# Two transformer layers with forgetting, latent and sliding-window attention branches

A Trainium2 kernel in raw Bass, and a series of changes to it. Each change is traced through the code, then its result is given.

The kernel runs `DEPTH` = 2 layers in a hardware loop on each engine, over a residual `h` that stays in SBUF. Weight blocks arrive in chunks of `BLK` = 8 in the order of `PLAN`; GpSimd takes part in splitting each chunk into a high and a low part, and the PE takes blocks in the order of `steps`. Matmul outputs go to four PSUM tiles `ps`, of which three hold projections and scores and `ps[3]` holds the sums of squares. ScalarE makes squares, a first guess of the inverse root and the high parts; VectorE refines the guess in `newton`, scales by `rstd` and writes queries, keys, values and low parts. Counting semaphores such as `qkv`, `tmd`, `free`, `krd` and `xld` order the engines, and VectorE also waits on its own increments where it reuses a buffer.

## The inputs

The reference program's inputs, by name, type and shape:

~~~text
x: float32 [1, 512, 1024]
meta_tokens: float32 [16, 1024]
norm1_g: float32 [2, 1024]
w_in: float32 [2, 1024, 5800]
fox_forget_b: float32 [2, 8]
fox_q_g: float32 [2, 64]
fox_k_g: float32 [2, 64]
mla_q_a_g: float32 [2, 256]
mla_w_q_up: float32 [2, 256, 768]
mla_kv_a_g: float32 [2, 128]
mla_w_kv_up: float32 [2, 128, 1024]
mla_q_g: float32 [2, 96]
mla_k_g: float32 [2, 96]
swa_q_g: float32 [2, 64]
swa_k_g: float32 [2, 64]
swa_sinks: float32 [2, 8]
w_branch: float32 [2, 3, 512, 1024]
w_o: float32 [2, 1024, 1024]
norm2_g: float32 [2, 1024]
ffn_w_up: float32 [2, 1024, 5632]
ffn_conv_w: float32 [2, 3, 5632]
ffn_conv_b: float32 [2, 5632]
ffn_w_down: float32 [2, 2816, 1024]
~~~

## The kernel

This version passes the check below. Parts that the changes do not touch are left out, as marked.

~~~python
import concourse.bass as bass
import numpy as np
from concourse import mybir
F32 = mybir.dt.float32
F32R = mybir.dt.float32r
ALU = mybir.AluOpType
ACT = mybir.ActivationFunctionType
AX = mybir.AxisListType
P = 128
D = 1024
DEPTH = 2
SEQ = 512
META = 16
T = META + SEQ
TH = T // 2
KD = D // P
HEADS = 8
HD = 64
ROPE = 32
MQ = HD + ROPE
D_FF = 2816
FT = D_FF // P
EPS = 1e-6
NEG = -1.0e30
BRANCH_TILES = HEADS * HD // P
QTILES = 1 + SEQ // P
FOX, MLA, SWA = range(3)
BLK = 8
CW = BLK * P
RAW, SPLIT = 2, 4
OFF = np.cumsum([0, 512, 512, 512, 8, 256, 128, 32, 512, 128, 128])
O_FQ, O_FK, O_FV, O_FF, O_CQ, O_CKV, O_KR, O_SQ, O_SK, O_SV, O_GATE = (int(v) for v in OFF)
PC_N1, PC_N2 = 0, 8
PC_FQ, PC_FK, PC_QA, PC_KVA, PC_MQ, PC_MK, PC_SQ, PC_SK, PC_FB = 16, 17, 18, 20, 21, 22, 23, 24, 25
PC_SINK = 26
PC_CW = 34
PC_CB = PC_CW + 3 * 2 * FT
PC_ALL = PC_CB + 2 * FT
CC_ID, CC_ONE, CC_PAIR, CC_MASK, CC_CS, CC_ALL = 0, 128, 256, 384, 512, 512 + T
DW = META + 2 * P
DIST_AT = [0, META]
for _b in range(2, QTILES + 1):
    DIST_AT.append(DIST_AT[-1] + (META + P if _b == 2 else DW))
SQUARED = {"fq": P, "fk": P, "sq": P, "sk": P, "cq": P, "ckv": P, "mq": MQ, "mk": HD}
MEAN_OF = {"fq": HD, "fk": HD, "sq": HD, "sk": HD, "cq": 2 * P, "ckv": P, "mq": MQ, "mk": MQ}
FILL_SPAN = 0.7
SP_CQ = KD
SP_MERGED = SP_CQ + 3
SP_NORM2 = SP_MERGED + KD
SP_FFN = SP_NORM2 + KD
def stream_plan():
    b = []
    def tile(what, rows, m):
        b.extend((what, k, m) for k in range(rows))
    pad = [("pad", 0, 0)]
    b += [("ff", k, 0) for k in range(4)] + pad * 4 + [("ff", k, 0) for k in range(4, 8)] + pad * 4
    b += [("fv", k, m) for k in range(KD) for m in range(4)]
    for m in range(4):
        tile("fq", KD, m)
    for m in range(4):
        tile("fk", KD, m)
    for m in range(2):
        tile("cq", KD, m)
    tile("ckv", KD, 0)
    tile("kr", KD, 0)
    b += [("mv", 0, m) for m in range(4)]
    for h in range(HEADS):
        tile("mq", 2, h)
    for h in range(HEADS):
        tile("mk", 1, h)
    b += pad * 4
    gb = {}
    for br in (FOX, MLA, SWA):
        gb[br] = []
        for d in range(KD):
            gb[br] += [(f"g{br}", k, d) for k in range(KD)] + [(f"y{br}", k, d) for k in range(BRANCH_TILES)]
    n_mla = len(b)
    b += gb[FOX]
    b += [("sv", k, 0) for k in range(KD)]
    for m in range(4):
        tile("sq", KD, m)
    tile("sk", KD, 0)
    b += gb[MLA] + gb[SWA]
# ... lines 84 to 93 left out
PLAN = stream_plan()
CHUNKS = len(PLAN) // BLK
def alibi_tables():
    i = np.arange(P)[:, None]
    out = []
    for b in range(1, QTILES):
# ... lines 100 to 106 left out
        if b == 1:
            band = band[:, P:]
        out.append(np.concatenate([meta, band], axis=1))
    m = np.arange(META)
    dm = np.zeros((P, META))
# ... lines 112 to 128 left out
class Signal:
    def __init__(self, nc, name, counts, before=0):
        self.sem = nc.alloc_semaphore(name)
        self.name, self.n = name, 0
        self.before = before
        self.per_layer = counts.get(name, 10 ** 5)
    def inc(self, ins, by=1):
        ins.then_inc(self.sem, by)
        self.n += by
        return self.n
    def skip(self, n):
        self.n += n
    def wait(self, eng, layer, n):
        eng.wait_ge(self.sem, layer * self.per_layer + (n + self.before))
class Unit:
    def __init__(self, i, br, b, h):
        self.i, self.br, self.b, self.h = i, br, b, h
        self.nq = P
        self.q0 = 0 if b == 0 else META + (b - 1) * P
        self.end = META if b == 0 else self.q0 + P
        if br == SWA and b > 2:
            self.ranges = [(0, META, 0), (self.q0 - P, 2 * P, META)]
            self.nk = DW
            tiles = [(0, 0), (b - 1, META), (b, META + P)]
        else:
            self.nk = self.end
            self.ranges = [(0, self.nk, 0)] if self.nk <= 512 else [(0, TH, 0), (TH, TH, TH)]
            tiles = [(t, 0 if t == 0 else META + (t - 1) * P) for t in range(b + 1)]
        self.base = 512 - TH if self.nk > 512 else 0
        n = len(tiles)
        cut = n if n <= 4 else 3
        self.parts = [tiles[:cut]] + ([tiles[cut:]] if cut < n else [])
        self.part_ids = []
def schedule():
# ... lines 163 to 168 left out
    def gemm(kind, m=0, stat=False):
# ... lines 170 to 174 left out
        if kind in SQUARED:
            ring = "k" if kind == "mk" else "a"
            mine = squares["mine"].setdefault(ring, [])
            t["sqn"], t["par"] = squares["n"], len(mine) % 2
            squares["n"] += 1
            mine.append(t)
            t["prev"] = mine[-3] if len(mine) > 2 else None
        return t
    def attention(br, fillers):
        us = []
        for b in range(QTILES - 1, -1, -1):
            for h in range(HEADS):
                u = Unit(len(units), br, b, h)
                units.append(u)
                us.append(u)
        fill = list(fillers)
        pending = []
        weights = [0.0]
        for u in us:
            weights.append(weights[-1] + 0.5 + u.nk / 264)
        done = 0
        steps.append(("S", us[0]))
        for j, u in enumerate(us):
            if j + 1 < len(us):
                steps.append(("S", us[j + 1]))
            want = min(len(fill), int(len(fill) * weights[j + 1] / weights[-1] / FILL_SPAN + 1e-9))
            for p in range(len(u.parts)):
                u.part_ids.append(parts["n"])
                parts["n"] += 1
                steps.append(("T", u, p))
                if done < want:
                    steps.append(("gemm", gemm(*fill[done])))
                    done += 1
                steps.append(("PV", u, p))
            while done < want:
                steps.append(("gemm", gemm(*fill[done])))
                done += 1
            if u.h == HEADS - 1:
                steps.append(("O", u))
                pending.append(u)
                while pending and done == len(fill):
                    steps.append(("OT", pending.pop(0)))
        assert not pending
        steps.append(("end", br))
    def project(kinds):
        late = []
        for t in kinds:
            if t["kind"] == "mv":
                while late:
                    steps.append(("stat", late.pop(0)))
            steps.append(("gemm", t))
            if late:
                steps.append(("stat", late.pop(0)))
            if t["stat"] is not None:
                late.append(t)
        for t in late:
            steps.append(("stat", t))
    def gate_branch(br):
        out = []
        for d in range(KD):
            out += [("g", (br, d)), ("y", (br, d))]
        return out
    project([gemm("ff"), gemm("fv")] + [gemm("fq", m, True) for m in range(4)]
            + [gemm("fk", m, True) for m in range(4)])
    attention(FOX, [])
    a = [gemm("cq", 0), gemm("cq", 1, True), gemm("ckv", 0, True), gemm("kr")]
    a[1]["tiles"], a[2]["tiles"] = a[0:2], a[2:3]
    a += [gemm("mv")]
# ... lines 243 to 247 left out
    for t in gate_branch(SWA):
        steps.append(("gemm", gemm(*t)))
    steps.append(("merged", None))
    inside = False
    ring = 0
    for s in steps:
# ... lines 254 to 258 left out
        elif s[0] == "gemm":
            t = s[1]
            if t["kind"] in ("fv", "mv", "sv"):
                t["slot"] = (0, 1, 2)
            elif inside:
                t["slot"] = (2,)
            else:
                t["slot"] = (ring % 3,)
                ring += 1
    last = {}
    for s in steps:
        if s[0] == "gemm":
            t = s[1]
            t["after"] = sorted({last[x] for x in t["slot"] if x in last})
            for x in t["slot"]:
                last[x] = t["g"]
    order = {"free": 0, "qkv": 0, "tmd": KD, "sgd": 0, "gmd": 0}
    freed = {}
    def frees(t, name, by=1):
        order[name] += by
        freed[t["g"]] = (name, order[name])
    for s in steps:
        if s[0] == "gemm":
            t = s[1]
            if t["kind"] in ("ff", "kr"):
                frees(t, "free")
            elif t["kind"] in ("fv", "mv", "sv"):
                frees(t, "qkv")
            elif t["kind"] == "g":
                frees(t, "sgd")
            elif t["kind"] == "y":
                frees(t, "gmd")
        elif s[0] == "stat":
            t = s[1]
            if t["kind"] == "mq":
                frees(t, "free")
                order["qkv"] += 1
            elif t["kind"] in ("cq", "ckv"):
                for x in t["tiles"]:
                    frees(x, "tmd")
            else:
                frees(t, "qkv")
    for s in steps:
        if s[0] == "gemm":
            s[1]["after"] = [freed[g] for g in s[1]["after"]]
    n_free = order["free"]
    return steps, units, tiles["n"], stats["n"], n_free
def build(nc, W, H, PRM, CST, DIST, OUT, counts):
    steps, units, n_tiles, n_stats, n_free = schedule()
    at = [(nc.sbuf_base + 63) // 64 * 64]
    def sb(name, shape, dt=F32, offset=None):
        size = int(np.prod(shape[1:])) * 4
        if offset is None:
            offset = at[0]
            at[0] += (size + 31) // 32 * 32
        t = nc.alloc_sbuf_tensor_at(name, shape, dt, offset=offset)
        return t
    h = sb("h", [P, KD, T])
    xh = sb("xh", [P, KD, T], F32R)
    xl = sb("xl", [P, KD, T], F32R)
    raw = sb("raw", [P, RAW, CW])
    wh = [sb(f"wh{i}", [P, CW], F32R) for i in range(SPLIT)]
    wl = [sb(f"wl{i}", [P, CW], F32R) for i in range(SPLIT)]
    attn_at = at[0]
    qt = sb("qt", [P, HEADS, T])
    kt = sb("kt", [P, HEADS, T])
# ... lines 325 to 345 left out
    al = sb("al", [P, FT, T], F32R)
    at[0] = max(at[0], end_attn)
    tmp_at = at[0]
    sq = sb("sq", [P, 2, T])
# ... lines 350 to 359 left out
    am = sb("am", [P, 2, T])
    at[0] = max(at[0], end_tmp)
    ssum = sb("ssum", [P, T])
    hsq = sq
# ... lines 364 to 378 left out
    ps = [nc.alloc_psum_tensor(f"ps{i}", [P, 1024], F32) for i in range(4)]
# ... lines 380 to 384 left out
    CENTRE = 512 - TH
    def full(slot):
        return ps[slot][:, CENTRE:CENTRE + T]
    def half(slot, j):
        return ps[slot][:, CENTRE + j * TH:CENTRE + (j + 1) * TH]
    def value_bank(tt):
        return ps[tt // 2][:, (tt % 2) * 512:(tt % 2) * 512 + 512]
    def S(name, before=0):
        s = Signal(nc, name, counts, before)
        signals.append(s)
        return s
    signals = []
    s_cst = nc.alloc_semaphore("constants_loaded")
    s_hin = nc.alloc_semaphore("input_loaded")
    s_prm = nc.alloc_semaphore("params_loaded")
    s_out = nc.alloc_semaphore("output_stored")
    s_raw = [nc.alloc_semaphore(f"chunk_loaded{i}") for i in range(RAW)]
    s_hi = nc.alloc_semaphore("chunk_high_part")
    s_w = nc.alloc_semaphore("chunk_split")
    s_start = nc.alloc_semaphore("chunk_started")
    s_ini = nc.alloc_semaphore("eps_set")
    s_dist = nc.alloc_semaphore("distances_loaded")
# ... lines 407 to 414 left out
    hup = S("residual_updated", KD)
    tmd = S("fp32_ready")
    thd = S("high_part_ready")
    xld = S("low_part_ready")
# ... lines 419 to 433 left out
    f4 = S("decay_rows_placed")
    krd = S("rope_key_squared")
    qkv = S("qkv_written")
    sgd = S("gate_ready")
    gmd = S("gate_used")
# ... lines 439 to 442 left out
    WO_TILES = KD
    UP_TILES = 2 * FT
# ... lines 445 to 448 left out
    for u in units:
        if u.h == 0:
            groups.append((u.br, u.b))
        group_of[(u.br, u.b)] = len(groups) - 1
    per_branch = QTILES
    qkv_end = {}
    n = 0
    for s in steps:
        if s[0] == "gemm" and s[1]["kind"] in ("fq", "fk", "fv", "mq", "mk", "mv", "sq", "sk", "sv"):
            n += 1
        if s[0] == "end":
            qkv_end[s[1]] = n
    parts_end = {}
    for u in units:
        parts_end[u.br] = max(parts_end.get(u.br, 0), max(u.part_ids) + 1)
    stat_norm = (0, n_stats)
    split_norm = (0, SP_NORM2)
    last_y, stat_of = {}, {}
    for s in steps:
        if s[0] == "stat":
            for x in s[1].get("tiles", [s[1]]):
                stat_of[x["g"]] = s[1]["stat"]
    for s in steps:
        if s[0] == "gemm" and s[1]["kind"] == "y":
            last_y[s[1]["m"][0]] = s[1]["g"]
    by_name = {"free": free, "qkv": qkv, "tmd": tmd, "sgd": sgd, "gmd": gmd}
    def tile_of(t, i):
        if isinstance(i, int):
            return t[:, i, :]
        return t[:, bass.ds(i, 1), :].rearrange("p a t -> p (a t)")
    block = nc.Block()
    with block as blk:
        @blk.sync
        def _(sp):
            def load(n, s):
                sp.dma_start(raw[:, s, :], W[n, :, :]).then_inc(s_raw[s], 16)
# ... lines 485 to 499 left out
            def split(n, s):
                r = s % RAW
                nc.gpsimd.tensor_copy(wh[s][:, :], raw[:, r, :]).then_inc(s_hi, 1)
                pool.wait_ge(s_hi, n + 1)
                nc.gpsimd.tensor_tensor(wl[s][:, :], raw[:, r, :], wh[s][:, :].bitcast(F32),
                                        ALU.subtract).then_inc(s_w, 1)
# ... lines 506 to 516 left out
        def _(act):
            def link(l, ins):
                ca.wait(act, l, ca.inc(ins))
            def split_high(l, count, out, in_):
                tmd.wait(act, l, count)
                thd.inc(nc.scalar.activation(out, in_, ACT.Copy))
            def rsqrt_guess(l, rows, n, stat):
                st.wait(act, l, stat + 1)
                if stat > 1:
                    rsd.wait(act, l, stat - 1)
                s_ = stat % 2
                link(l, nc.scalar.activation(y0[0:rows, s_, :], full(3)[0:rows, :], ACT.Ln,
                                             scale=1.0 / n, bias=gts[0:rows, 2:3]))
                nc.scalar.activation(ms[0:rows, s_, :], full(3)[0:rows, :], ACT.Identity,
                                     scale=1.0 / n, bias=gts[0:rows, 2:3])
                y0d.inc(nc.scalar.activation(y0[0:rows, s_, :], y0[0:rows, s_, :], ACT.Exp, scale=-0.5))
# ... lines 533 to 540 left out
                def norm_input(which):
                    rsqrt_guess(l, P, D, stat_norm[which])
                    for k in range(KD):
                        split_high(l, split_norm[which] + k + 1, xh[:, k, :], tmp[:, k % 2, :])
# ... lines 545 to 621 left out
                def square_residual(base, i, par):
                    hup.wait(act, l, i + (base + 1))
                    ssd.wait(act, l, i + (base - 1))
                    hsd.inc(nc.scalar.activation(hsq[:, par, :], tile_of(h, i), ACT.Square))
# ... lines 626 to 651 left out
        def _(pe):
            pe.wait_ge(s_cst, 16)
            with pe.Fori(0, DEPTH) as l:
                cur = {"b": 0}
                def block_at(c, i, chunk_no):
                    if i == 0:
                        pe.wait_ge(s_w, chunk_no + 1)
                        cur["fresh"] = True
                    a = i * P
                    return wh[c][:, a:a + P], wl[c][:, a:a + P]
                def issued(ins):
                    if cur.get("fresh"):
                        ins.then_inc(s_start, 1)
                        cur["fresh"] = False
                def take():
                    b = cur["b"]
                    cur["b"] += 1
                    c = b // BLK
                    return block_at(c % SPLIT, b % BLK, l * CHUNKS + c)
                def take_padded():
                    if cur["b"] % BLK == BLK // 2:
                        cur["b"] += BLK // 2
                    return take()
# ... lines 675 to 687 left out
                def tok(tt):
                    return slice(0, P) if tt == 0 else slice(META + (tt - 1) * P, META + tt * P)
# ... lines 690 to 707 left out
                def xk(t):
                    return lambda k: t[:, k, :]
                def stat(rhs, lhs, rows, first=True, last=True):
                    for j in range(2):
                        ins = nc.tensor.matmul(half(3, j), lhs[0:rows, :], rhs[0:rows, j * TH:(j + 1) * TH],
                                               start=first, stop=last)
                    return ins
                def norm_stat(which):
                    ssd.wait(pe, l, KD * which)
                    st.inc(stat(ssum, ones, P))
                last_bank3 = {"v": None}
                def bank3_free():
                    if last_bank3["v"]:
                        last_bank3["v"][0].wait(pe, l, last_bank3["v"][1])
                norm_stat(0)
                def x_ready(base):
                    seen = set()
                    def get(t):
                        def f(k):
                            if k not in seen:
                                seen.add(k)
                                xld.wait(pe, l, base + k + 1)
                            return t[:, k, :]
                        return f
                    return get
                norm_x = x_ready(split_norm[0])
                for s in steps:
                    if s[0] == "gemm":
                        t = s[1]
                        kind = t["kind"]
                        for name, count in t["after"]:
                            by_name[name].wait(pe, l, count)
                        slot = t["slot"][0]
                        if kind == "ff":
                            mm.inc(rows_out(slot, take_padded, norm_x(xh), norm_x(xl), KD))
                            cur["b"] += BLK // 2
                        elif kind in ("fq", "fk", "cq", "ckv", "kr", "sq", "sk", "g"):
                            mm.inc(rows_out(slot, take, xk(xh), xk(xl), KD))
                        elif kind == "mq":
# ... lines 747 to 749 left out
                        elif kind == "mk":
# ... lines 751 to 753 left out
                            if t["m"] == HEADS - 1:
                                cur["b"] += 4
                        elif kind in ("fv", "sv"):
                            mm.inc(tokens_out(xk(xh), xk(xl), KD, 512 if kind == "fv" else P))
                        elif kind == "mv":
                            xld.wait(pe, l, SP_CQ + 3)
# ... lines 760 to 764 left out
                    elif s[0] == "stat":
# ... lines 766 to 769 left out
                        sqd.wait(pe, l, t["sqn"] + 1)
                        if kind == "cq":
                            stat(sq[:, 1 - t["par"], :], ones, P, True, False)
                            st.inc(stat(sq[:, t["par"], :], ones, P, False, True))
                        elif kind == "mk":
                            st.inc(stat(ksq[:, t["par"], :], ones, MQ))
                        elif kind == "mq":
                            st.inc(stat(sq[:, t["par"], :], ones, MQ))
                        elif kind == "ckv":
                            st.inc(stat(sq[:, t["par"], :], ones, P))
                        else:
                            st.inc(stat(sq[:, t["par"], :], pair, P))
                    elif s[0] == "S":
                        u = s[1]
                        if u.h == 0 and u.b == QTILES - 1:
                            qkv.wait(pe, l, qkv_end[u.br])
                            if u.br == FOX:
                                f4.wait(pe, l, 32)
                        if u.i >= 2:
                            pd.wait(pe, l, u.i - 1)
                        rows = {FOX: HD + 2, MLA: P, SWA: HD}[u.br]
                        kh = u.h // 4 if u.br == SWA else u.h
                        for k0, kn, col in u.ranges:
                            ins = nc.tensor.matmul(ps[u.i % 2][0:u.nq, u.base + col:u.base + col + kn],
# ... lines 794 to 807 left out
                    elif s[0] == "PV":
# ... lines 809 to 812 left out
                        if p == 0 and u.h == 0 and gi > 0:
                            ond.wait(pe, l, gi)
                        vh = u.h // 4 if u.br == SWA else u.h
                        for j, (kt_i, col) in enumerate(u.parts[p]):
                            kn = META if kt_i == 0 else P
                            first = p == 0 and j == 0
                            final = p == len(u.parts) - 1 and j == len(u.parts[p]) - 1
# ... lines 820 to 833 left out
                    elif s[0] == "end":
                        pd.wait(pe, l, max(u.i for u in units if u.br == s[1]) + 1)
                        old.wait(pe, l, QTILES * (s[1] + 1))
                c0 = cur["b"] // BLK
                assert cur["b"] % BLK == 0
                def loop_tile(n, c, first_chunk, slot, x_hi, x_lo, nk, start_chunk):
                    pos = {"b": 0}
                    def blocks():
                        b = pos["b"]
                        pos["b"] += 1
                        cc = c + b // BLK
                        return block_at(cc % SPLIT, b % BLK, n + (start_chunk + cc))
                    return rows_out(slot, blocks, x_hi, x_lo, nk)
# ... lines 847 to 875 left out
        def _(dve):
            def link(l, ins):
                cd.wait(dve, l, cd.inc(ins))
            nc.vector.memset(gts[:, 2:3], EPS).then_inc(s_ini, 1)
            dve.wait_ge(s_hin, 16 * (KD // 4))
            dve.sem_inc(hup.sem, KD)
            for k in range(KD):
                dve.wait_ge(hsd.sem, k + 1)
                if k == 0:
                    nc.vector.tensor_copy(ssum[:, :], hsq[:, 0, :]).then_inc(ssd.sem, 1)
                else:
                    dve.wait_ge(ssd.sem, k)
                    nc.vector.tensor_tensor(ssum[:, :], ssum[:, :], hsq[:, k % 2, :], ALU.add).then_inc(ssd.sem, 1)
            dve.wait_ge(s_cst, 16)
            with dve.Fori(0, DEPTH) as l:
                rstd_used = []
                def newton(stat):
                    y0d.wait(dve, l, stat + 1)
                    s_ = stat % 2
                    link(l, nc.vector.scalar_tensor_tensor(out=na[:, :], in0=y0[:, s_, :], scalar=-0.5,
                                                           in1=y0[:, s_, :], op0=ALU.mult, op1=ALU.mult))
                    link(l, nc.vector.tensor_tensor(na[:, :], na[:, :], ms[:, s_, :], ALU.mult))
                    for used in rstd_used:
                        used.wait(dve, l, used.n)
                    rstd_used.clear()
                    rsd.wait(dve, l, rsd.inc(nc.vector.scalar_tensor_tensor(
                        out=rstd[:, :], in0=na[:, :], scalar=1.5, in1=y0[:, s_, :],
                        op0=ALU.add, op1=ALU.mult)))
                def low(out, hi, tile):
                    thd.wait(dve, l, xld.n + 1)
                    return xld.inc(nc.vector.tensor_tensor(out, tile, hi.bitcast(F32), ALU.subtract))
                def norm_input(which):
                    y0d.wait(dve, l, stat_norm[which] + 1)
                    nc.vector.memset(ssum[:, :], 0.0)
                    newton(stat_norm[which])
                    rstd_used.append(tmd)
                    assert tmd.n == split_norm[which]
                    pc = PC_N1 if which == 0 else PC_N2
                    def scale(k):
                        if k >= 2:
                            xld.wait(dve, l, split_norm[which] + k - 1)
                        tmd.inc(nc.vector.scalar_tensor_tensor(
                            out=tmp[:, k % 2, :], in0=h[:, k, :], scalar=prm[:, pc + k:pc + k + 1],
                            in1=rstd[:, :], op0=ALU.mult, op1=ALU.mult))
                    scale(0)
                    for k in range(KD):
                        if k + 1 < KD:
                            scale(k + 1)
                        low(xl[:, k, :], xh[:, k, :], tmp[:, k % 2, :])
                dve.wait_ge(s_prm, l * 16 + 16)
                dve.wait_ge(s_ini, 1)
                nc.vector.tensor_scalar(gts[:, 0:1], prm[:, PC_FQ:PC_FQ + 1], HD ** -0.5, None, ALU.mult)
                nc.vector.tensor_scalar(gts[:, 1:2], prm[:, PC_SQ:PC_SQ + 1], HD ** -0.5, None, ALU.mult)
                link(l, nc.vector.tensor_scalar(nsink[:, :], prm[:, PC_SINK:PC_SINK + HEADS], -1.0, None, ALU.mult))
                norm_input(0)
                for s in steps:
                    if s[0] == "stat":
                        t = s[1]
                        kind = t["kind"]
                        src = full(t["slot"][0])
                        newton(t["stat"])
                        rstd_used.append(tmd if kind in ("cq", "ckv") else qkv)
                        if kind in ("fq", "fk", "sq", "sk"):
                            dst = qt if kind in ("fq", "sq") else kt
                            g = {"fq": gts[:, 0:1], "sq": gts[:, 1:2], "fk": prm[:, PC_FK:PC_FK + 1],
                                 "sk": prm[:, PC_SK:PC_SK + 1]}[kind]
                            for e in range(2):
                                r = slice(e * HD, (e + 1) * HD)
                                ins = nc.vector.scalar_tensor_tensor(
                                    out=dst[0:HD, 2 * t["m"] + e, :], in0=src[r, :], scalar=g[r, :],
                                    in1=rstd[r, :], op0=ALU.mult, op1=ALU.mult)
                            qkv.inc(ins)
                        elif kind == "cq":
                            for k in range(2):
                                t_ = t["tiles"][k]
                                tmd.inc(nc.vector.scalar_tensor_tensor(
                                    out=tmp[:, k, :], in0=full(t_["slot"][0]),
                                    scalar=prm[:, PC_QA + k:PC_QA + k + 1], in1=rstd[:, :],
                                    op0=ALU.mult, op1=ALU.mult))
                            for k in range(2):
                                low(latl[:, k, :], lath[:, k, :], tmp[:, k, :])
                        elif kind == "ckv":
                            xld.wait(dve, l, xld.n)
                            tmd.inc(nc.vector.scalar_tensor_tensor(
                                out=tmp[:, 0, :], in0=src, scalar=prm[:, PC_KVA:PC_KVA + 1], in1=rstd[:, :],
                                op0=ALU.mult, op1=ALU.mult))
                            low(latl[:, 2, :], lath[:, 2, :], tmp[:, 0, :])
                        elif kind == "mq":
                            free.wait(dve, l, free.inc(nc.vector.tensor_tensor(tmp[:, t["m"] % 2, :], src, gq[:, :],
                                                                               ALU.mult)))
                            qkv.inc(nc.vector.tensor_tensor(qt[:, t["m"], :], tmp[:, t["m"] % 2, :], rstd[:, :],
                                                            ALU.mult))
                        elif kind == "mk":
                            nc.vector.tensor_tensor(kt[HD:P, t["m"], :], krr[HD:P, :], rstd[HD:P, :], ALU.mult)
                            qkv.inc(nc.vector.scalar_tensor_tensor(
                                out=kt[0:HD, t["m"], :], in0=src[0:HD, :], scalar=prm[0:HD, PC_MK:PC_MK + 1],
                                in1=rstd[0:HD, :], op0=ALU.mult, op1=ALU.mult))
                    elif s[0] == "gemm":
                        t = s[1]
                        kind = t["kind"]
                        src = full(t["slot"][0])
                        if kind == "ff":
                            mm.wait(dve, l, t["g"] + 1)
                            free.inc(nc.vector.tensor_scalar(fz[0:8, :], src[0:8, :], prm[0:8, PC_FB:PC_FB + 1], None,
                                                             ALU.add))
                            free.wait(dve, l, free.n)
                            f1.inc(nc.vector.tensor_scalar(fm[0:8, :], fz[0:8, :], 0.0, None, ALU.min))
                            f2.wait(dve, l, 1)
                            f1.wait(dve, l, 1)
                            link(l, nc.vector.tensor_tensor(fs[0:8, :], fm[0:8, :], fl[0:8, :], ALU.subtract))
                            link(l, nc.vector.tensor_tensor_scan(ld[0:8, :], cs[0:8, :], fs[0:8, :], 0.0,
                                                                 ALU.mult, ALU.add))
                            link(l, nc.vector.tensor_scalar(nld[0:8, :], ld[0:8, :], -1.0, None, ALU.mult))
                            nc.vector.memset(qt[HD:HD + 2, :, :], 1.0)
                            f3.inc(nc.vector.memset(kt[HD:HD + 2, :, :], 1.0))
                        elif kind in ("fv", "mv", "sv"):
                            width = P if kind == "sv" else HEADS * HD
                            mm.wait(dve, l, t["g"] + 1)
                            for tt in range(QTILES):
                                rows = META if tt == 0 else P
                                ins = nc.vector.tensor_copy(v[0:rows, tt, 0:width], value_bank(tt)[0:rows, 0:width])
                            qkv.inc(ins)
                        elif kind == "kr":
                            mm.wait(dve, l, t["g"] + 1)
                            gk = tmp[:, 1, :]
                            xld.wait(dve, l, xld.n)
                            nc.vector.tensor_scalar(gq[:, :], cs, prm[:, PC_MQ:PC_MQ + 1], MQ ** -0.5,
                                                    ALU.mult, ALU.mult)
                            link(l, nc.vector.tensor_scalar(gk, cs, prm[:, PC_MK:PC_MK + 1], None, ALU.mult))
                            t1, t2 = na, rstd
                            krd.wait(dve, l, 2)
                            nc.vector.tensor_tensor(t1[HD:MQ, :], src[HD:MQ, :], gk[HD:MQ, :], ALU.mult)
                            link(l, nc.vector.tensor_tensor(t2[HD:MQ, :], src[MQ:P, :], gk[MQ:P, :], ALU.mult))
                            nc.vector.tensor_tensor(krr[HD:MQ, :], t1[HD:MQ, :], t2[HD:MQ, :], ALU.add)
                            free.wait(dve, l, free.inc(nc.vector.tensor_tensor(krr[MQ:P, :], t1[HD:MQ, :],
                                                                               t2[HD:MQ, :], ALU.add)))
                        elif kind == "y":
                            br, d = t["m"]
                            mm.wait(dve, l, t["g"] + 1)
                            sgd.wait(dve, l, gmd.n + 1)
                            gate = gsb[:, gmd.n % 2, :]
                            dst = merged[:, d, :] if br == FOX else tmp[:, d % 2, :]
                            gmd.inc(nc.vector.scalar_tensor_tensor(out=dst, in0=gate, scalar=1.0, in1=src,
                                                                   op0=ALU.add, op1=ALU.mult))
                            if br != FOX:
                                gmd.wait(dve, l, gmd.n)
                                ins = nc.vector.tensor_tensor(merged[:, d, :], merged[:, d, :], tmp[:, d % 2, :],
                                                              ALU.add)
                                if br == MLA:
                                    link(l, ins)
                                else:
                                    tmd.inc(ins)
                    elif s[0] == "end":
                        pvd.wait(dve, l, parts_end[s[1]])
                    elif s[0] == "merged":
                        for k in range(KD):
                            low(xl[:, k, :], xh[:, k, :], merged[:, k, :])
                    elif s[0] == "S":
# ... lines 1034 to 1039 left out
                        if u.br == SWA:
                            if u.b == QTILES - 1 and u.h == 0:
                                dve.wait_ge(s_dist, l * 16 + 16)
                            link(l, nc.vector.scalar_tensor_tensor(
                                out=sc, in0=dist[0:u.nq, DIST_AT[u.b]:DIST_AT[u.b + 1]], scalar=-(2.0 ** -(u.h + 1)), in1=sc, op0=ALU.mult, op1=ALU.add))
                            link(l, nc.vector.tensor_reduce(nraw[0:u.nq, gi % 2, u.h:u.h + 1], sc, AX.X, ALU.max,
                                                            negate=True))
                            mxd.inc(nc.vector.tensor_tensor(nmax[0:u.nq, gi % 2, u.h:u.h + 1],
                                                            nraw[0:u.nq, gi % 2, u.h:u.h + 1],
                                                            nsink[0:u.nq, u.h:u.h + 1], ALU.min))
                        else:
                            w = u.end - u.q0
                            dg = sc[:, u.nk - w:u.nk]
                            link(l, nc.vector.tensor_tensor(dg, dg, mask[:, 0:w], ALU.add))
                            mxd.inc(nc.vector.tensor_reduce(nmax[0:u.nq, gi % 2, u.h:u.h + 1], sc, AX.X, ALU.max,
                                                            negate=True))
                    elif s[0] == "O":
# ... lines 1057 to 1082 left out
                def residual(base_g, base, i, slot, scale):
                    mm.wait(dve, l, i + (base_g + 1))
                    hup.inc(nc.vector.scalar_tensor_tensor(out=tile_of(h, i), in0=full(slot), scalar=scale,
                                                           in1=tile_of(h, i), op0=ALU.mult, op1=ALU.add))
                    hsd.wait(dve, l, i + (base + 1))
                    ssd.wait(dve, l, i + base)
                    ssd.inc(nc.vector.tensor_tensor(ssum[:, :], ssum[:, :], hsq[:, slot % 2, :], ALU.add))
# ... lines 1090 to 1094 left out
                norm_input(1)
                tm0, x0 = tmd.n, xld.n
                assert tm0 == SP_FFN and x0 == SP_FFN, (tm0, x0)
                with dve.Fori(0, FT - 1, 2) as f:
                    for j in range(2):
# ... lines 1100 to 1113 left out
                        sid.wait(dve, l, f + (j + 1))
                        tmd.inc(nc.vector.tensor_tensor(am[:, j, :], si[:, j, :], cv[:, j, :], ALU.mult))
                        tmd.wait(dve, l, f + (tm0 + j + 1))
                        thd.wait(dve, l, f + (x0 + j + 1))
                        xld.inc(nc.vector.tensor_tensor(tile_of(al, f + j), am[:, j, :],
                                                        tile_of(ah, f + j).bitcast(F32), ALU.subtract))
                for s_, n_ in ((cd, 4), (free, 4), (tmd, 2), (xld, 2)):
                    s_.skip(n_ * (FT // 2 - 1))
                with dve.Fori(0, KD - 3, 4) as m:
# ... lines 1123 to 1127 left out
def pack_weights(inp):
    zero = np.zeros((P, P), np.float32)
    half = ROPE // 2
    def block(l, what, k, m):
        w_in = inp["w_in"][l]
        r = slice(k * P, (k + 1) * P)
        at = {"fq": O_FQ, "fk": O_FK, "fv": O_FV, "cq": O_CQ, "ckv": O_CKV, "sq": O_SQ, "sk": O_SK, "sv": O_SV}
        if what == "pad":
            return zero
# ... lines 1137 to 1168 left out
    W = np.zeros((DEPTH * CHUNKS, P, CW), np.float32)
# ... lines 1170 to 1176 left out
    def cols(x, n):
        return x.reshape(n, P).T
# ... lines 1179 to 1197 left out
def kernel(**inputs):
# ... lines 1199 to 1209 left out
    def program(counts):
        nc = bacc.Bacc("TRN2", target_bir_lowering=False, num_devices=1, dynamic_dma_scratch_size=2048)
        args = [nc.dram_tensor(n, a.shape, F32, kind="ExternalInput").ap() for n, a in arrays.items()]
        args.append(nc.dram_tensor("out", (P, KD, SEQ), F32, kind="ExternalOutput").ap())
        return nc, build(nc, *args, counts)
# ... lines 1215 to 1221 left out
~~~

## The check

Each version is built for the chip and then run in the instruction-level simulator with its race detector on. The run must end, and the outputs must be finite and agree with the reference within bounds. A version can fail by a data race (a PSUM bank conflict among them), a semaphore race, a deadlock, NaN or inf, wrong values, a read of memory that it has not written, or a refusal by the build. The simulator fills memory that was never written with NaN and refuses most reads of bytes that still belong to an earlier tile.

## Change 1, to the kernel above

~~~diff
--- before.py
+++ after.py
@@ -300,7 +300,10 @@
                 frees(t, "qkv")
     for s in steps:
         if s[0] == "gemm":
-            s[1]["after"] = [freed[g] for g in s[1]["after"]]
+            latest = {}
+            for name, count in (freed[g] for g in s[1]["after"]):
+                latest[name] = max(count, latest.get(name, 0))
+            s[1]["after"] = list(latest.items())
     n_free = order["free"]
     return steps, units, tiles["n"], stats["n"], n_free
 def build(nc, W, H, PRM, CST, DIST, OUT, counts):
@@ -895,9 +898,6 @@
                     link(l, nc.vector.scalar_tensor_tensor(out=na[:, :], in0=y0[:, s_, :], scalar=-0.5,
                                                            in1=y0[:, s_, :], op0=ALU.mult, op1=ALU.mult))
                     link(l, nc.vector.tensor_tensor(na[:, :], na[:, :], ms[:, s_, :], ALU.mult))
-                    for used in rstd_used:
-                        used.wait(dve, l, used.n)
-                    rstd_used.clear()
                     rsd.wait(dve, l, rsd.inc(nc.vector.scalar_tensor_tensor(
                         out=rstd[:, :], in0=na[:, :], scalar=1.5, in1=y0[:, s_, :],
                         op0=ALU.add, op1=ALU.mult)))
~~~

The change keeps only the highest count per semaphore in each GEMM's `after` list and removes from `newton` the loop that waits on `rstd_used`. Two things are to be checked: whether one wait per semaphore on its highest count covers every earlier release of the PSUM slots, and whether every earlier read of `rstd` has finished when `newton` overwrites it.

Each entry of an `after` list is a semaphore name and a count, and the PE runs `by_name[name].wait(pe, l, count)`, which is a `wait_ge`. Counts in `order` only rise: from `KD` = 8, the two "cq" tiles get `tmd` 9 and 10 and "ckv" gets 11. A list with `tmd` 10 and `tmd` 11 becomes `tmd` 11, and a semaphore at 11 has passed 10. Different names keep one entry each, so every release is still waited for.

All printed readers of `rstd` are `nc.vector` instructions: `scale`, the "stat" kinds and the `krr` sums. Before `newton` writes `rstd` it issues two writes of `na`, and `link` waits for each to complete. They stand behind the readers in a queue that is strict FIFO. The Trainium skill, "VectorE: DVE Perf Modes", states that one intervening Vector instruction removes even a stale read after a write; here two completed ones separate the old reads from the overwrite.

Verdict: it passes the check.

Result: the version passed the check.

## Change 2, to the kernel above

This one passes the check and is taken as given; a later change starts from it.

~~~diff
--- before.py
+++ after.py
@@ -961,6 +961,8 @@
                                 op0=ALU.mult, op1=ALU.mult))
                             low(latl[:, 2, :], lath[:, 2, :], tmp[:, 0, :])
                         elif kind == "mq":
+                            if t["m"] >= 2:
+                                qkv.wait(dve, l, qkv.n - 1)
                             free.wait(dve, l, free.inc(nc.vector.tensor_tensor(tmp[:, t["m"] % 2, :], src, gq[:, :],
                                                                                ALU.mult)))
                             qkv.inc(nc.vector.tensor_tensor(qt[:, t["m"], :], tmp[:, t["m"] % 2, :], rstd[:, :],
@@ -1007,6 +1009,7 @@
                             nc.vector.tensor_tensor(t1[HD:MQ, :], src[HD:MQ, :], gk[HD:MQ, :], ALU.mult)
                             link(l, nc.vector.tensor_tensor(t2[HD:MQ, :], src[MQ:P, :], gk[MQ:P, :], ALU.mult))
                             nc.vector.tensor_tensor(krr[HD:MQ, :], t1[HD:MQ, :], t2[HD:MQ, :], ALU.add)
+                            krd.wait(dve, l, 2)
                             free.wait(dve, l, free.inc(nc.vector.tensor_tensor(krr[MQ:P, :], t1[HD:MQ, :],
                                                                                t2[HD:MQ, :], ALU.add)))
                         elif kind == "y":
~~~

## Change 3, on top of change 1

~~~diff
--- before.py
+++ after.py
@@ -898,6 +898,9 @@
                     link(l, nc.vector.scalar_tensor_tensor(out=na[:, :], in0=y0[:, s_, :], scalar=-0.5,
                                                            in1=y0[:, s_, :], op0=ALU.mult, op1=ALU.mult))
                     link(l, nc.vector.tensor_tensor(na[:, :], na[:, :], ms[:, s_, :], ALU.mult))
+                    for used in rstd_used:
+                        used.wait(dve, l, used.n)
+                    rstd_used.clear()
                     rsd.wait(dve, l, rsd.inc(nc.vector.scalar_tensor_tensor(
                         out=rstd[:, :], in0=na[:, :], scalar=1.5, in1=y0[:, s_, :],
                         op0=ALU.add, op1=ALU.mult)))
@@ -961,6 +964,8 @@
                                 op0=ALU.mult, op1=ALU.mult))
                             low(latl[:, 2, :], lath[:, 2, :], tmp[:, 0, :])
                         elif kind == "mq":
+                            if t["m"] >= 2:
+                                qkv.wait(dve, l, qkv.n - 1)
                             free.wait(dve, l, free.inc(nc.vector.tensor_tensor(tmp[:, t["m"] % 2, :], src, gq[:, :],
                                                                                ALU.mult)))
                             qkv.inc(nc.vector.tensor_tensor(qt[:, t["m"], :], tmp[:, t["m"] % 2, :], rstd[:, :],
~~~

The change puts the `rstd_used` wait loop back into `newton` and adds a `qkv` wait before the "mq" write to `tmp` from the third head on. Two things are to be checked: whether `qkv.n - 1` is a count already issued that covers the last read of that `tmp` half, and whether the loop's waits cover every reader of `rstd` before its overwrite.

`qkv` counts one "fv", four "fq", four "fk" and one "mv" before the first "mq", so head `m` moves it from 10 + m to 11 + m. The added line waits for `qkv.n - 1` = 9 + m. Head `m - 2` set that value with the `qkv.inc` on its multiply into `qt`, the last reader of `tmp[:, t["m"] % 2, :]`. The increment precedes the wait in the same queue, so the wait both covers the read and can be met.

`rstd_used` gets `tmd` in `norm_input` and for "cq" and "ckv", and `qkv` for the other kinds. `used.n` is taken when the loop runs, so the first "fq" tile waits for `tmd` 8, after all eight `scale` reads. "fq", "fk", "sq", "sk" and "mk" read `rstd` twice and increment on the second read; the first stands ahead of it in VectorE's strict FIFO queue. "kr" uses `rstd` as `t2`, and its last read ends with `free.wait(dve, l, free.inc(`. Within a layer every reader is covered by a wait ahead of the overwrite in `newton`; the `scale` reads in `norm_input(1)` are closed by the `thd` waits in `low`.

Verdict: it passes the check.

Result: the version passed the check.

## Change 4, on top of change 3

~~~diff
--- before.py
+++ after.py
@@ -937,7 +937,6 @@
                         kind = t["kind"]
                         src = full(t["slot"][0])
                         newton(t["stat"])
-                        rstd_used.append(tmd if kind in ("cq", "ckv") else qkv)
                         if kind in ("fq", "fk", "sq", "sk"):
                             dst = qt if kind in ("fq", "sq") else kt
                             g = {"fq": gts[:, 0:1], "sq": gts[:, 1:2], "fk": prm[:, PC_FK:PC_FK + 1],
@@ -964,8 +963,6 @@
                                 op0=ALU.mult, op1=ALU.mult))
                             low(latl[:, 2, :], lath[:, 2, :], tmp[:, 0, :])
                         elif kind == "mq":
-                            if t["m"] >= 2:
-                                qkv.wait(dve, l, qkv.n - 1)
                             free.wait(dve, l, free.inc(nc.vector.tensor_tensor(tmp[:, t["m"] % 2, :], src, gq[:, :],
                                                                                ALU.mult)))
                             qkv.inc(nc.vector.tensor_tensor(qt[:, t["m"], :], tmp[:, t["m"] % 2, :], rstd[:, :],
~~~

The change stops recording `tmd` or `qkv` in `rstd_used` at each "stat" step and drops the `qkv` wait before the "mq" write to `tmp`. Two things are to be checked: whether the previous tile's reads of `rstd` have finished when `newton` overwrites it, and whether the multiply two heads earlier has finished reading its `tmp` half when "mq" rewrites it.

The printed readers of `rstd` at "stat" steps are all `nc.vector` instructions, and so is its writer in `newton`. Between a tile's last read and the next overwrite in `newton` stand two writes of `na`, and `link` holds the queue until each has completed. VectorE's queue is strict FIFO, and the Trainium skill, "VectorE: DVE Perf Modes", counts one intervening Vector instruction as enough even for reading a fresh result. With two completed ones in between, the previous tile has consumed `rstd` before it changes.

Head `m - 2` reads its `tmp` half in the multiply into `qt`. Behind it stand head `m - 1`'s `newton`, with two `link` waits and `rsd.wait(dve, l, rsd.inc(`, then its write of the other half under `free.wait(dve, l, free.inc(`, then its own multiply. Head `m` runs `newton` once more, with three more waited instructions, and only then writes `tmp[:, t["m"] % 2, :]`. Seven later instructions have completed on the same in-order queue, so the read is over.

Verdict: it passes the check.

Result: the version passed the check.

## Change 5, on top of change 2

~~~diff
--- before.py
+++ after.py
@@ -1005,7 +1005,6 @@
                                                     ALU.mult, ALU.mult)
                             link(l, nc.vector.tensor_scalar(gk, cs, prm[:, PC_MK:PC_MK + 1], None, ALU.mult))
                             t1, t2 = na, rstd
-                            krd.wait(dve, l, 2)
                             nc.vector.tensor_tensor(t1[HD:MQ, :], src[HD:MQ, :], gk[HD:MQ, :], ALU.mult)
                             link(l, nc.vector.tensor_tensor(t2[HD:MQ, :], src[MQ:P, :], gk[MQ:P, :], ALU.mult))
                             nc.vector.tensor_tensor(krr[HD:MQ, :], t1[HD:MQ, :], t2[HD:MQ, :], ALU.add)
~~~

The change removes the `krd` wait ahead of the "kr" products and keeps the one before the last write to `krr`. Two things are to be checked: whether the accesses that `krd` counts may safely overlap the products into `t1` and `t2` and the first `krr` write, and whether the `free` increment still follows both accesses that `krd` counts.

`krd` is "rope_key_squared". "mk" squares `SQUARED["mk"]` = 64 rows, while its statistic sums `MQ` = 96 rows of `ksq[:, t["par"], :]`; the two counted squares supply rows 64 to 95 of both halves. They read the "kr" output in PSUM, and only ScalarE can be that reader: PE and GpSimd cannot read PSUM, and VectorE is the waiter. The product into `t1` reads `src[HD:MQ, :]`, the same rows and columns. Ahead of it VectorE waits on `mm`, on its own `xld` and on its own chain through `link`; none of these counts the squares.

Rows 64 to 95 are one 32-partition quadrant. The Trainium skill, "PSUM — Partial Sum Buffer", forbids two engines in one bank and quadrant at the same time, reads against reads included, and reports wrong data on the chip.

The `free` increment still follows both squares, because the kept wait stands before it. That wait comes only after both products and the first `krr` sum have been issued, so the first product and a Square read one PSUM bank unordered.

Verdict: it fails with a data race.

Result: the version failed with a data race.

~~~text
PsumBankConflict: PSUM bank conflict (core 0): DVE READ(ps0) and the earlier Activation READ(ps0) both use PSUM bank 0, partitions 64-95, and nothing orders them: the earlier instruction is Activation instruction #160 and engine DVE is only synchronized with Activation instructions through #158. Two engines may not access one 2048-byte PSUM bank within the same 32-partition quadrant at the same time, reads included and whether or not their bytes overlap (here partitions 64-95 on Activation and 64-95 on DVE): the bank is one single-ported RAM per partition and the hardware does not arbitrate. On trn2 the NEFF runs to completion and NRT reports TRAINIUM_NC_ERROR_TYPE_PSUM_COLLISION (NRT_EXEC_COMPLETED_WITH_ERR, code 1004), a colliding read can return corrupted data and a colliding Activation or DVE write is mostly dropped; measured for every pairing of a PE write, an Activation read or write and a DVE read or write in one block, clean across quadrants and across banks. Order the two with a semaphore wait, or put them on different banks. (neuron-cc's scheduler fences such pairs, in a pass concourse does not run; Tile serializes the accesses to each PSUM bank.)
[cut]
~~~

## Change 6, on top of change 3

~~~diff
--- before.py
+++ after.py
@@ -54,11 +54,11 @@
         b.extend((what, k, m) for k in range(rows))
     pad = [("pad", 0, 0)]
     b += [("ff", k, 0) for k in range(4)] + pad * 4 + [("ff", k, 0) for k in range(4, 8)] + pad * 4
-    b += [("fv", k, m) for k in range(KD) for m in range(4)]
     for m in range(4):
         tile("fq", KD, m)
     for m in range(4):
         tile("fk", KD, m)
+    b += [("fv", k, m) for k in range(KD) for m in range(4)]
     for m in range(2):
         tile("cq", KD, m)
     tile("ckv", KD, 0)
@@ -964,8 +964,6 @@
                                 op0=ALU.mult, op1=ALU.mult))
                             low(latl[:, 2, :], lath[:, 2, :], tmp[:, 0, :])
                         elif kind == "mq":
-                            if t["m"] >= 2:
-                                qkv.wait(dve, l, qkv.n - 1)
                             free.wait(dve, l, free.inc(nc.vector.tensor_tensor(tmp[:, t["m"] % 2, :], src, gq[:, :],
                                                                                ALU.mult)))
                             qkv.inc(nc.vector.tensor_tensor(qt[:, t["m"], :], tmp[:, t["m"] % 2, :], rstd[:, :],
~~~

The change moves the "fv" weight blocks behind the "fq" and "fk" blocks in `stream_plan` and drops the `qkv` wait before the "mq" write to `tmp`. Two things are to be checked: whether the waits in `newton` cover the read of that `tmp` half two heads earlier, and whether the block order in `PLAN` equals the order in which `take` consumes blocks.

An "mq" step still runs `rstd_used.append(tmd if kind in ("cq", "ckv") else qkv)`, so from head 1 on head `m`'s `newton` waits for `qkv.n`. With ten increments before head 0 that value is 10 + m, and the multiply of head `m - 2`, the reader of the `tmp` half, set 9 + m. The remaining loop covers it.

`take` uses `cur["b"]` in the order of `steps`, and `schedule` still calls `project([gemm("ff"), gemm("fv")]`, followed by "fq" and "fk". "ff" with its padding uses blocks 0 to 15. The GEMM "fv" then takes `KD` × 4 = 32 blocks, 16 to 47, which `PLAN` now fills with "fq". The four "fq" tiles take 48 to 79, now "fk", and the four "fk" tiles take 80 to 111, now "fv".

The lengths add up to the same 96 blocks, so "cq" starts at 112 as it should, and every chunk count and semaphore still matches. Values, queries and keys of the `FOX` branch are each multiplied with another matrix's weights, and the outputs come out finite but wrong.

Verdict: it gives wrong values.

Result: the version gave wrong values.

~~~text
output 0 (1, 512, 1024): relative error 5.749e-01 (under 2e-2 is asked for); farthest at (0, 13, 925): -7.670289039611816 for 1.8610687255859375
~~~

## Change 7, on top of change 3

~~~diff
--- before.py
+++ after.py
@@ -911,7 +911,6 @@
                     y0d.wait(dve, l, stat_norm[which] + 1)
                     nc.vector.memset(ssum[:, :], 0.0)
                     newton(stat_norm[which])
-                    rstd_used.append(tmd)
                     assert tmd.n == split_norm[which]
                     pc = PC_N1 if which == 0 else PC_N2
                     def scale(k):
@@ -964,8 +963,6 @@
                                 op0=ALU.mult, op1=ALU.mult))
                             low(latl[:, 2, :], lath[:, 2, :], tmp[:, 0, :])
                         elif kind == "mq":
-                            if t["m"] >= 2:
-                                qkv.wait(dve, l, qkv.n - 1)
                             free.wait(dve, l, free.inc(nc.vector.tensor_tensor(tmp[:, t["m"] % 2, :], src, gq[:, :],
                                                                                ALU.mult)))
                             qkv.inc(nc.vector.tensor_tensor(qt[:, t["m"], :], tmp[:, t["m"] % 2, :], rstd[:, :],
~~~

The change stops `norm_input` from recording `tmd` in `rstd_used` and drops the `qkv` wait before the "mq" write to `tmp`. Two things are to be checked: whether all `scale` reads of `rstd` have finished when the next writer of `rstd` runs, and whether the read of the `tmp` half two heads earlier has finished when "mq" rewrites it.

`scale` increments `tmd` once per read of `rstd`, eight times in `norm_input(0)`. For k = 7, `low` runs `thd.wait(dve, l, xld.n + 1)` with `xld.n` = 7, so VectorE waits for `thd` 8. ScalarE raises `thd` to 8 in `split_high`, after `tmd.wait(act, l, count)` with count `split_norm[which] + k + 1` = 8. Passing that `low` therefore means that all eight `scale` instructions have completed. The next writer of `rstd`, the first "fq" tile's `newton`, stands behind it in the queue. In `norm_input(1)` the same chain runs from `SP_NORM2` up to `SP_FFN`.

"mq" steps still append `qkv` to `rstd_used`. Ten increments precede head 0, so from head 1 on head `m`'s `newton` waits for `qkv.n` = 10 + m. The multiply of head `m - 2`, which read `tmp[:, t["m"] % 2, :]`, set 9 + m. That read has completed before head `m` writes the half, without a wait of its own.

Verdict: it passes the check.

Result: the version passed the check.
